# A change to a kernel

A Trainium2 kernel in raw Bass. Each change is traced through the code before it is run; then its result is given, and at the end why.

## The inputs

From the reference program:

~~~python
D_MODEL = 1024
BATCH = 1
SEQ = 256
DEPTH = 2
D_FF = 2816
DN_HEADS = 4
DN_HEAD_DIM = 128
DN_KEY_DIM = DN_HEADS * DN_HEAD_DIM
DN_VAL_DIM = DN_HEADS * DN_HEAD_DIM
DN_CONV = 4
DN_CHUNK = 64
CV_CHANNELS = 512
CV_KERNEL = 31
MLA_HEADS = 4
MLA_Q_LORA = 384
MLA_KV_LORA = 256
MLA_NOPE = 128
MLA_ROPE = 64
MLA_V = 128
ATTN_BLOCK = 128
ROPE_THETA = 10000.0
N_BRANCHES = 3
DEEPNORM_ALPHA = (2 * DEPTH) ** 0.25
DEEPNORM_BETA = (8 * DEPTH) ** -0.25
NORM_EPS = 1e-5
IN_SIZES = (DN_KEY_DIM, DN_KEY_DIM, DN_VAL_DIM, DN_VAL_DIM, DN_HEADS, DN_HEADS,
            2 * CV_CHANNELS, MLA_Q_LORA, MLA_KV_LORA, MLA_ROPE, N_BRANCHES * D_MODEL)
D_IN = sum(IN_SIZES)
N_MIXERS = 2
CONV_WIDTH = 3
ATTN_GROUPS = ((128, 1), (512, 4), (2048, 16))
N_GROUPS = len(ATTN_GROUPS)
HEADS_PER_GROUP = 5
HEAD_DIM = 64
ATTN_WIDTH = N_GROUPS * HEADS_PER_GROUP * HEAD_DIM
N_EXPERTS = 8
TOP_K = 2
D_FF_EXPERT = 2816
RMS_EPS = 1e-6
N_EVEN = (DEPTH + 1) // 2
N_ODD = DEPTH // 2
def setup_inputs(seed=0):
    out = dict(first_inputs(seed))
    for name, value in second_inputs(seed + 1).items():
        if name != "x":
            out[name + "_2"] = value
    return out
def setup_inputs(seed=0):
    import zlib
    import numpy as np
    out = dict(_drawn_inputs(seed))
    spreads = {}
    factors = {'b_gate': 8.0,
     'dn_a_log': 2.888,
     'dn_norm_w': 18.223,
     'cv_glu_b': 7.794,
     'cv_dw_b': 6.033,
     'cv_ln_g': 8.0,
     'cv_ln_b': 8.0,
     'cv_b_pw2': 4.579,
     'mla_q_norm_w': 8.0,
     'mla_kv_norm_w': 8.0}
    for name, (base, spread) in spreads.items():
        noise = np.random.default_rng([zlib.crc32(name.encode()), seed]).standard_normal(out[name].shape)
        drawn = base * np.exp(spread * noise) if base else spread * noise
        out[name] = jnp.asarray(drawn.astype(out[name].dtype))
    for name, factor in factors.items():
        out[name] = (out[name] * factor).astype(out[name].dtype)
    return out
~~~

## The kernel

This version passes the check below. Parts that the changes do not touch are left out, as marked.

~~~python
from contextlib import ExitStack
import numpy as np
import concourse.bass as bass
from concourse import mybir
F32 = mybir.dt.float32
F32R = mybir.dt.float32r
I32 = mybir.dt.int32
ALU = mybir.AluOpType
ACT = mybir.ActivationFunctionType
AX = mybir.AxisListType
P = 128
SEQ, D, DEPTH = 256, 1024, 2
# ... lines 13 to 116 left out
def build(nc, a, out):
    with ExitStack() as ctx:
# ... lines 119 to 149 left out
        ident = sb("ident", [P, P])
# ... lines 151 to 156 left out
        level = sb("level", [P, 6, P])
# ... lines 158 to 179 left out
        banks = ctx.enter_context(nc.psum_tensor("banks", [P, 8, 512], F32))
# ... lines 181 to 376 left out
        def expert_done(i, name, before=False):
            return i * E_LOADS + load_number(name) + 1 - (E_LOADS if before else 0)
        def expert_half(i, name, h, before=False):
# ... lines 380 to 409 left out
        def _(sp):
            def row(ap):
                return ap.to_broadcast([P, ap.shape[-1]])
# ... lines 413 to 622 left out
        def _(pool):
# ... lines 624 to 627 left out
            nc.gpsimd.memset(ident[:], 0.0)
            keep(ident[:], ALU.not_equal, [[-1, P]], 0, 1, 1.0)
            pool.drain().then_inc(const_ready, 1)
            for tile, value in ((ones, 1.0), (causal, 0.0), (prefix, 1.0), (strict, 1.0), (same, 1.0), (in_chunk, 0.0), (level, 1.0)):
# ... lines 632 to 638 left out
            for i in range(6):
                b = 1 << i
                m = P // (2 * b)
                tile = level[:, i, :].rearrange("p (m s r) -> p m s r", s=2, r=b)
# ... lines 643 to 656 left out
            for i in range(6):
                b = 1 << i
                nc.gpsimd.memset(level[:, i, :].rearrange("p (m s r) -> p m s r", s=2, r=b)[:, :, 1, :], 0.0)
            pool.drain().then_inc(const_ready, 1)
            for l in range(DEPTH):
                pool.wait_ge(z_taken, l + 1)
                z = z_tok.rearrange("p t (h v) -> p (t h) v", h=HEADS)
                nc.gpsimd.tensor_tensor(z, z, norm_row[:].rearrange("p (o v) -> p o v", o=1).to_broadcast([P, TT * HEADS, HD]),
# ... lines 665 to 672 left out
        mm = nc.tensor.matmul
        FIRST_BANK = 1
        def turn(out, tile):
            k = tile.shape[0]
            return nc.tensor.transpose(out, tile, ident[0:k, 0:k])
# ... lines 678 to 773 left out
                    mm(banks[:, 4, :], slot_x_parts[0][:, k, :], high[:, k, :], start=k == 0, stop=False)
                    mm(banks[:, 4, :], slot_x_parts[0][:, k, :], low[:, k, :], start=False, stop=False)
            for h in range(2):
                pe.wait_ge(x_low, FFNS * 2 + h + 1)
                for k in range(KD // 2 * h, KD // 2 * (h + 1)):
                    last = mm(banks[:, 4, :], slot_x_parts[1][:, k, :], high[:, k, :], start=False, stop=k == KD - 1)
                last.then_inc(expert_used, 1)
        def expert_in_pe(pe, i, name, bank, skipped=0):
            w = expert_parts(name)
            cols = expert_cols(int(name[1]))
            for h in range(2):
                pe.wait_ge(expert_lo, expert_half(i, name, h))
                for k in range(KD // 2 * h, KD // 2 * (h + 1)):
                    last = split_mm(banks[:, bank, 0:cols], [v[:, k, :] for v in slot_x_parts], [v[:, k, :] for v in w], k == 0, k == KD - 1)
                last.then_inc(expert_used, 1 if h else 1 + skipped)
        def expert_gate_pe(pe, i, s, step):
            pe.wait_ge(silu_done, step)
            expert_in_pe(pe, i, f"g{s}", 4)
        def expert_up_pe(pe, i, s, step, skipped=0):
            pe.wait_ge(unit_ready, step)
            expert_in_pe(pe, i, f"u{s}", 5, skipped)
        def expert_turn_pe(pe, s, step):
            pe.wait_ge(unit_ready, step + 2)
            for f in range(expert_cols(s) // P):
                last = turn(banks[:, 3, f * P:(f + 1) * P], ffn_tmp[:, E_WIDTH + f * P:E_WIDTH + (f + 1) * P])
            last.then_inc(turned, 1)
        def expert_down_pe(pe, i, s, step, skipped=0):
            pe.wait_ge(act_ready, step + 1)
            w = expert_parts(f"d{s}")
            blocks = expert_cols(s) // P
            def block(f, c):
                return split_mm(banks[:, c, :], [u[:, f, :] for u in slot_unit_parts], [v[:, f, c * 512:(c + 1) * 512] for v in w],
                                s == 0 and f == 0, s == E_STEPS - 1 and f == blocks - 1)
            if s == E_STEPS - 1:
                pe.wait_ge(expert_lo, expert_half(i, f"d{s}", 1))
                for c in range(2):
                    for f in range(blocks):
                        last = block(f, c)
                    if c == 0:
                        last.then_inc(down_done, 1)
                last.then_inc(expert_used, 2 + skipped)
            else:
                for h in range(2):
                    pe.wait_ge(expert_lo, expert_half(i, f"d{s}", h))
                    for f in range(blocks // 2 * h, blocks // 2 * (h + 1)):
                        for c in range(2):
                            last = block(f, c)
                    last.then_inc(expert_used, 1)
        def expert_pe(pe, i, final=False):
            at = E_AT + i * E_STEPS
            expert_gate_pe(pe, i, 1, at + 2)
            pe.wait_ge(weigh_ready, DEPTH + 2 + i + 1)
            pe.wait_ge(sum_done, i * 2 + 2)
            for t in range(TT):
                last = turn(banks[:, 2, t * P:(t + 1) * P], weigh[:, t, :])
            last.then_inc(weigh_turned, 1)
            expert_turn_pe(pe, 0, at)
            expert_up_pe(pe, i, 1, at + 2)
            expert_down_pe(pe, i, 0, at)
            for s in range(2, E_STEPS):
                expert_gate_pe(pe, i, s, at + s + 1)
                expert_turn_pe(pe, s - 1, at + s - 1)
                expert_up_pe(pe, i, s, at + s + 1)
                if s == E_STEPS - 2 and not final:
                    gather_pe(pe, i + 1)
                expert_down_pe(pe, i, s - 1, at + s - 1)
            expert_turn_pe(pe, E_STEPS - 1, at + E_STEPS - 1)
            if not final:
                pe.wait_ge(x_low, (i + 1 + FFNS) * 2 + 2)
                expert_gate_pe(pe, i, 0, at + E_STEPS + 1)
            expert_down_pe(pe, i, E_STEPS - 1, at + E_STEPS - 1, 2 if final else 0)
            if not final:
                expert_up_pe(pe, i, 0, at + E_STEPS + 1)
            pe.wait_ge(slots_split, DEPTH + i + 1)
            pe.wait_ge(weigh_taken, LOWS_END + i + 1)
            if not final:
                pe.wait_ge(x_ready, SECOND_END[1] + i + 2)
            for t in range(TT):
                for c in range(2):
                    bank = banks[:, (2, 6)[t] + c, :]
                    mm(bank, weighT[:, t, :], slot_out[:, c * 512:(c + 1) * 512], start=True, stop=False)
                    last = mm(bank.rearrange("p (a b) -> p a b", a=4), weighT[:, t, :], slot_rest(c), start=False, stop=True)
                last.then_inc(scattered, 1)
        def spin(bank, n):
            for _ in range(n):
                mm(banks[:, bank, :], ident[:], level[:, 0:4, :].rearrange("p i c -> p (i c)"), start=True, stop=True)
        def mod_pe(pe, m, columns, blocks=range(24)):
            pe.wait_ge(mod_summed, m + 1)
            for i, b in enumerate(blocks):
                last = mm(columns[:, i:i + 1], mod_sum[:, b * P:(b + 1) * P], ones[:, 0:1], start=True, stop=True)
            return last
        def turn_h(pe, done, fill=0, mod=None):
            for t in range(TT):
                if t == 1 and fill:
# ... lines 868 to 873 stand in the diff
                    if t == 1 and half == 0:
                        pe.wait_ge(norm_half, done // 2 + 1)
                    elif t == 1:
                        pe.wait_ge(norm_done, done + 2)
                    for j in range(4):
                        b = 4 * half + j
                        last = turn(banks[:, (6, 4)[t] + half, j * P:(j + 1) * P], H[:, t, b * P:(b + 1) * P])
                    last.then_inc(turned, 1)
            if mod is not None:
                mod_pe(pe, mod, banks[:, 0, 18:24], range(18, 24)).then_inc(mod_col_done, 1)
        act_fn = nc.scalar.activation
        def panel_high(act, n, s, landed_, done, tile, weights, high):
            act.wait_ge(landed_, (n + s) * 16 + 16)
            act.wait_ge(done, n + s + 1)
            for half in halves(tile):
                act_fn(weights[0][:, half, :], tile[:, half, :], ACT.Copy).then_inc(high, 1)
        def halves(tile):
            k = tile.shape[1] // 2
            return slice(0, k), slice(k, 2 * k)
        def gate_act(act, n, s):
            panel_high(act, n, s, gate_in, gate_done, gate_w, gate_parts, gate_high)
        def up_act(act, n, s):
            panel_high(act, n, s, up_in, up_done, up_w, up_parts, up_high)
        def down_act(act, n, s):
            panel_high(act, n, s, down_in, down_done, down_w, down_parts, down_high)
        def turned_tile(t):
            bank = (6, 4)[t]
            return banks[:, bank:bank + 2, :].rearrange("p h (j c) -> p (h j) c", j=4)
        def turned_act(act, before):
            act.wait_ge(turned, before + 2)
            act_fn(x_parts[0][:, :, 0:P], turned_tile(0), ACT.Copy).then_inc(x_high, 1)
            for half, done in ((slice(0, 4), x_half), (slice(4, 8), x_high)):
                act.wait_ge(turned, before + 2 + half.stop // 4)
                act_fn(x_parts[0][:, half, P:], turned_tile(1)[:, half, :], ACT.Copy).then_inc(done, 1)
        def x_high_act(act, x=x_parts, width=SEQ):
            for half in halves(HT):
                act_fn(x[0][:, half, :], HT[:, half, 0:width], ACT.Copy).then_inc(x_high, 1)
        def silu_act(act, n, s, width, bank=4):
            act.wait_ge(gate_done, n + s + 2)
            act.wait_ge(unit_ready, n + s + 1)
            act_fn(ffn_tmp[:, 0:width], banks[:, bank, 0:width], ACT.Silu).then_inc(silu_done, 1)
        def rest_act(act, dst, bank):
            act_fn(v3(ffn_tmp, dst, FB, SEQ), banks[:, bank:bank + FB, SEQ:], ACT.Copy).then_inc(rest_copied, 1)
        def ffn_act(act, n, last_down=last_down_parts):
            def step(s, first=False, final=False):
                if final or first:
                    silu_act(act, n, s, FB * SEQ, FIRST_BANK if first else 4)
                else:
                    act.wait_ge(gate_done, n + s + 2)
                    act.wait_ge(unit_ready, n + s + 1)
                    rest_act(act, 0, 4)
                if final:
                    panel_high(act, n, s, down_in, gate_done, down_w, last_down, down_high)
                else:
                    gate_act(act, n, s + 1)
                    if not first:
                        act.wait_ge(gate_added, wide_steps(n, s) + 1)
                        act_fn(ffn_tmp[:, 0:FB * SEQ], ffn_tmp[:, 0:FB * SEQ], ACT.Silu).then_inc(silu_done, 1)
                        act.wait_ge(up_done, n + s + 2)
                        rest_act(act, FB * SEQ, 6)
                    up_act(act, n, s + 1)
                    down_act(act, n, s)
                act.wait_ge(unit_ready, n + s + 2)
                act_fn((last_unit_parts if final else unit_parts)[0], act_t, ACT.Copy).then_inc(unit_high, 1)
            up_act(act, n, 0)
            step(0, first=True)
            with act.Fori(1, NS - 1) as s:
                step(s)
            step(NS - 1, final=True)
        def expert_high_act(act, i, name, skipped=0, which=(0, 1)):
            loads, own = slot_loads(name)
            extra = 1 if E_SLOT[name] in (E_SLOT["g0"], E_SLOT["u0"]) else 0
            tile, high = expert_tile(name), expert_high(name)
            at = E_ORDER.index(name) - 3
            whole = E_ORDER[at] in E_NARROW and name not in E_NARROW
            for h in which:
                half = halves(tile)[h]
                landed_half, base = ((expert_in, E_IN), (expert_in_second, [0] + [DEPTH] * 5))[h]
                act.wait_ge(landed_half[E_SLOT[name]], base[E_SLOT[name]] + (i * loads + own + extra) * 16 + 16)
                act.wait_ge(expert_used, expert_half(i, E_ORDER[at], 1 if whole else h, at < 0))
# ... lines 954 to 1005 left out
        def wide(ap, *dims):
            if len(dims) == 2:
                return ap.rearrange("p (a o) -> p a o", o=1).to_broadcast([P, *dims])
            return ap.rearrange("p (a b o) -> p a b o", b=dims[1], o=1).to_broadcast([P, *dims])
# ... lines 1010 to 1702 left out
        def mixer_vec(dve, l):
# ... lines 1704 to 1818 left out
            tt(lower.rearrange("p t h c -> p (t h) c"), lower.rearrange("p t h c -> p (t h) c"),
               one(strict[:]).to_broadcast([P, TT * HEADS, P]), ALU.mult)
            tt(qk.rearrange("p t h c -> p (t h) c"), qk.rearrange("p t h c -> p (t h) c"),
               one(prefix[:]).to_broadcast([P, TT * HEADS, P]), ALU.mult)
# ... lines 1823 to 1840 left out
            def part_vec(i):
                tt(part.rearrange("p t h c -> p (t h) c"), lower.rearrange("p t h c -> p (t h) c"),
                   level[:, i + 1:i + 2, :].to_broadcast([P, TT * HEADS, P]), ALU.mult).then_inc(part_ready, 1)
            inv8 = inv.rearrange("p t h c -> p (t h) c")
            tt(inv8, lower.rearrange("p t h c -> p (t h) c"), level[:, 0:1, :].to_broadcast([P, TT * HEADS, P]), ALU.mult)
            dve.drain()
            tt(inv8, one(ident[:]).to_broadcast([P, TT * HEADS, P]), inv8, ALU.subtract).then_inc(inv_start, 1)
# ... lines 1848 to 1943 left out
            nc.vector.tensor_reduce(o_sum, sq8, AX.X, ALU.add).then_inc(o_var, 1)
            dve.wait_ge(o_std, l + 1)
            nc.vector.reciprocal(o_scale, o_scale)
            dve.drain()
            tt(o8, o8, wide(o_scale, TT * HEADS, HD), ALU.mult)
            dve.drain()
            dve.wait_ge(z_scaled, l + 1)
            tt(o8, o8, z_tok.rearrange("p t (h c) -> p (t h) c", h=HEADS), ALU.mult).then_inc(o_ready, 1)
            for j in range(2, 4):
                cv_merge(j)
            low(26, 27)
            def merge(j, first_y, first_gate, bank):
                dve.wait_ge(y_done, l * 12 + first_y + j + 1)
                tt(branch, banks[:, bank + j, :].rearrange("p (a b) -> p a b", a=2), gates[:, first_gate + 2 * j:first_gate + 2 * j + 2, :], ALU.mult)
                dve.drain()
                m = merged[:, 2 * j:2 * j + 2, :]
                tt(m, m, branch, ALU.add).then_inc(y_merged, 1)
                dve.drain()
            dve.wait_ge(qv_done, l + 1)
            for t in range(TT):
                q = banks[:, 3, t * SEQ:(t + 1) * SEQ].rearrange("p (h c) -> p h c", h=HEADS)
                k = lora[:, t, QL + KVL:704].rearrange("p (o c) -> p o c", o=1)
                for heads, src, dsts in ((HEADS, q, (q_rot[:, t, :, :],)), (1, k, (k_rot[:, t, 0:1, :], k_rot[:, t, 1:2, :]))):
                    cos = cosine[:, 0, t:t + 1, :].to_broadcast([P, heads, HALF])
                    sin = sine[:, 0, t:t + 1, :].to_broadcast([P, heads, HALF])
                    at = (t * 5 + (0 if heads > 1 else 4)) * HALF
                    part_ = [rope_t[:, i, at:at + heads * HALF].rearrange("p (h c) -> p h c", h=heads) for i in range(4)]
                    x1, x2 = src[:, :, 0:HALF], src[:, :, HALF:]
                    tt(part_[0], x1, cos, ALU.mult)
                    tt(part_[1], x2, sin, ALU.mult)
                    tt(part_[2], x2, cos, ALU.mult)
                    tt(part_[3], x1, sin, ALU.mult)
                    dve.drain()
                    for dst in dsts:
                        tt(dst[:, :, 0:HALF], part_[0], part_[1], ALU.subtract)
                        tt(dst[:, :, HALF:], part_[2], part_[3], ALU.add)
            dve.drain().then_inc(q_rotated, 1)
            low(27, 28)
            for i in range(2):
                two = slice(2 * i, 2 * i + 2)
                out_low_vec(3 + i, oT_parts[1][:, two, :], banks[:, i, :].rearrange("p (h s) -> p h s", h=2), oT_parts[0][:, two, :])
            dve.wait_ge(score_done, l + 1)
            mask = one(causal[:]).to_broadcast([P, 2, P])
            for j in range(2):
                src = banks[:, 4 + 3 * j, 0:SEQ].rearrange("p (h c) -> p h c", h=2)
                tt(first_s[:, j::2, :], src, mask, ALU.add)
                src = banks[:, 5 + j, :].rearrange("p (h c) -> p h c", h=2)
                nc.vector.tensor_copy(second_s[:, j::2, 0:P], src[:, :, 0:P])
                tt(second_s[:, j::2, P:], src[:, :, P:], mask, ALU.add)
            dve.drain()
            nc.vector.tensor_reduce(s_max[:, 0:4], first_s, AX.X, ALU.max)
            nc.vector.tensor_reduce(s_max[:, 4:8], second_s, AX.X, ALU.max)
            dve.drain()
            ts(s_max, s_max, -MLA_SCALE, None, ALU.mult).then_inc(max_ready, 1)
            low(28, 29)
            merge(0, 4, 0, 0)
            dve.wait_ge(exp_ready, l + 1)
            nc.vector.reciprocal(s_sum, s_sum)
            dve.drain()
            tt(first_s, first_s, wide(s_sum[:, 0:4], HEADS, P), ALU.mult)
            tt(second_s, second_s, wide(s_sum[:, 4:8], HEADS, SEQ), ALU.mult).then_inc(prob_ready, 1)
            merge(1, 4, 0, 0)
            merge(2, 4, 0, 0)
            low(29, 30)
            merge(3, 4, 0, 0)
            for i in range(2):
                two = slice(2 * i, 2 * i + 2)
                out_low_vec(5 + i, moT_parts[1][:, two, :], banks[:, i, :].rearrange("p (h s) -> p h s", h=2), moT_parts[0][:, two, :])
            def merged_low(j):
                two = slice(2 * j, 2 * j + 2)
                out_low_vec(7 + j, merged_parts[1][:, two, :], merged[:, two, :], merged_parts[0][:, two, :])
            merge(0, 8, 2 * KD, 4)
            low(30, 31)
            merged_low(0)
            merge(1, 8, 2 * KD, 4)
            low(31, 32)
            merged_low(1)
            merge(2, 8, 2 * KD, 4)
            merge(3, 8, 2 * KD, 4)
            merged_low(2)
            merged_low(3)
            low(32, 34)
        NORMS = DEPTH * LN_LAYER
        NORM_SPINS = (0, 3, 3, 3)
        FFN2 = DEPTH * FFN_LAYER
        FFNS = 2 * DEPTH + 1
        PAIRS, TAKEN = DEPTH * 22, DEPTH * 23
        @block.tensor
        def _(pe):
            for s in (gate_done, up_done, down_done):
                pe.drain().then_inc(s, 1)
            pe.wait_ge(const_ready, 1)
            pe.wait_ge(setup_row, 112)
            pe.wait_ge(pos_ready, 1)
            turn(banks[:, 3, 0:P], rows[:, 0, :])
            turn(banks[:, 3, P:P + 32], rows[0:32, 1, :])
# ... lines 2040 to 2046 stand in the diff
                turn_h(pe, l * 6 + 4, fill=4)
                spin(0, 1)
                ffn_pe(pe, n + NS, l * 2 + 1, LAST_DOWN[l])
            pe.wait_ge(norm_done, DEPTH * 6 + 1)
            mod_pe(pe, 2 * DEPTH - 1, banks[:, 0, 0:24]).then_inc(mod_col_done, 1)
            def norm_pe(j):
                for t in range(TT):
                    if t == 1:
                        spin(1, NORM_SPINS[j])
                    pe.wait_ge(norm_done, 2 * (NORMS + 1 + j) + t + 1)
                    for q in range(4):
                        for half in range(2):
                            b = 2 * q + half
                            last = turn(banks[:, 4 + q, half * SEQ + t * P:half * SEQ + (t + 1) * P], normed[j][:, t, b * P:(b + 1) * P])
                        if t == TT - 1:
                            last.then_inc(turned, 1)
                pe.wait_ge(diag_ready, j + 1)
# ... lines 2064 to 2069 stand in the diff
                pe.wait_ge(panel_in[use % 2], landed_second(use))
                return panel[use % 2]
            def second_half_ready(q):
                pe.wait_ge(half_low, DEPTH * MIX_HALVES + q + 1)
                return second_half(q)[:0:-1]
            norm_pe(0)
            tile = v3(panel_ready(0), 0, KD, PANEL)
            for j in range(2):
                for half in range(2):
                    c = (2 * j + half) * P
                    for k in range(KD):
                        last = mm(banks[:, 4 + j, half * SEQ:(half + 1) * SEQ], tile[:, k, c:c + P], HT[:, k, :],
                                  start=k == 0, stop=k == KD - 1)
                last.then_inc(pair_done, 1)
            pe.wait_ge(mix_low, DEPTH + 1)
            for use in SECOND_COLUMNS:
                for j in range(2):
                    i = 2 * use + j
                    if i >= 4:
                        pe.wait_ge(pair_taken, TAKEN + i - 3)
                    weights = second_half_ready(2 * SECOND_SPLITS.index(use) + j)
                    for half in range(2):
                        for k in range(KD):
                            last = split_mm(banks[:, 4 + i % 4, half * SEQ:(half + 1) * SEQ], [w[:, k, half * P:(half + 1) * P] for w in weights],
                                            [v[:, k, :] for v in second_x_parts], k == 0, k == KD - 1)
                    last.then_inc(pair_done, 1)
            pe.wait_ge(grow_ready, 1)
            for i in range(2):
                tile = v3(panel_ready(6 + i), 0, 4, D)
                pe.wait_ge(conv_ready, 2 * i + 2)
                for t in range(TT):
                    for k in range(4):
                        for c in range(2):
                            last = mm(banks[:, 2 * t + c, :], conv_o[:, 4 * i + k, t * P:(t + 1) * P], tile[:, k, c * 512:(c + 1) * 512],
                                      start=i == 0 and k == 0, stop=i == 1 and k == 3)
                    if i == 1:
                        last.then_inc((tile_done, mix_done)[t], 1)
            norm_pe(1)
            ffn_pe(pe, FFN2, FFNS - 1)
            norm_pe(2)
            tile = v3(panel_ready(8), 0, KD, PANEL)
            for t in range(TT):
                for k in range(KD):
                    last = mm(banks[:, 4 + t, 0:PANEL], HT[:, k, t * P:(t + 1) * P], tile[:, k, :], start=k == 0, stop=k == KD - 1)
                last.then_inc(pair_done, 1)
            pe.wait_ge(mix_low, DEPTH + 2)
            for use in SECOND_ROWS:
                i = 2 * (use - 8)
                cols = SECOND_PANELS[use][1][0][4]
                if i >= 4:
                    pe.wait_ge(pair_taken, TAKEN + 8 + i - 2)
                for h in range(2):
                    weights = second_half_ready(2 * SECOND_SPLITS.index(use) + h)
                    for t in range(TT):
                        for j in range(4):
                            k = 4 * h + j
                            last = split_mm(banks[:, 4 + (i + t) % 4, 0:cols], [v[:, k, t * P:(t + 1) * P] for v in second_x_parts],
                                            [w[:, j, :] for w in weights], k == 0, k == KD - 1)
                        if h == 1:
                            last.then_inc(pair_done, 1)
                    if h == 0:
                        last.then_inc(half_used, 1)
            pe.wait_ge(pair_taken, TAKEN + 8 + 12)
            for t in range(TT):
                pe.wait_ge(a_rotated, t + 1)
                for q in range(8):
                    for half in range(2):
                        b = 2 * (q // 2) + half
                        n = min(P, AW - b * P)
                        c = (q % 2) * AW + b * P
                        last = turn(banks[0:n, q, half * SEQ + t * P:half * SEQ + (t + 1) * P], a_rot[:, t, c:c + n])
                    if t == TT - 1:
                        last.then_inc(a_turned, 1)
            for h in range(AH):
                if h >= 8:
                    pe.wait_ge(a_masked, h - 7)
                else:
                    pe.wait_ge(a_qk_ready, h // 2 + 1)
                    pe.wait_ge(a_k_ready, TT + h // 2 + 1)
                r, b = slice((h % 2) * AD, (h % 2 + 1) * AD), h // 2
                mm(banks[:, h % 8, 0:P], a_qT[r, b, 0:P], a_kT[r, b, 0:P], start=True, stop=True)
                mm(banks[:, h % 8, P:3 * P], a_qT[r, b, P:], a_kT[r, b, :], start=True, stop=True).then_inc(a_scored, 1)
            pe.wait_ge(a_masked, 8)
            spin(7, 4)
            pe.wait_ge(a_masked, AH)
            for h in range(AH + 1):
                if h < AH:
                    pe.wait_ge(a_exp, h + 1)
                    if h >= 4:
                        pe.wait_ge(a_pT_ready, h - 3)
                    for i in range(3):
                        last = turn(banks[:, 4 + h % 4, i * P:(i + 1) * P], a_s[:, h, i * P:(i + 1) * P])
                    last.then_inc(a_pT_done, 1)
                if h:
                    g = h - 1
                    pe.wait_ge(a_pT_ready, g + 1)
                    c = (g % 8) * AD
                    v = a_v[:, :, g * AD:(g + 1) * AD]
                    mm(banks[:, g // 8, c:c + AD], a_pT[:, g, 0, :], v[:, 0, :], start=True, stop=True)
# ... lines 2169 to 2174 stand in the diff
                    for half in range(2):
                        b = 2 * q + half
                        n = min(P, AW - b * P)
# ... lines 2178 to 2183 stand in the diff
                for k in range(KD):
                    n = min(P, AW - k * P)
                    for c in range(2):
                        last = mm(banks[:, 2 * t + c, :], a_oT[0:n, k, t * P:(t + 1) * P], tiles[k // 4][0:n, k % 4, c * 512:(c + 1) * 512],
                                  start=k == 0, stop=k == KD - 1)
                last.then_inc((tile_done, mix_done)[t], 1)
            norm_pe(3)
            for t in range(TT):
                for k in range(KD):
                    last = mm(banks[:, 6, t * NE:(t + 1) * NE], HT[:, k, t * P:(t + 1) * P], router[:, k, :], start=k == 0, stop=k == KD - 1)
            last.then_inc(route_done, 1)
            spin(5, 3)
            pe.wait_ge(chosen_ready, 1)
            for t in range(TT):
                mm(banks[:, 7, t * NE:(t + 1) * NE], prefix[:], chosen[:, t, :], start=True, stop=t == 0)
                if t:
                    mm(banks[:, 7, t * NE:(t + 1) * NE], ones[:], chosen[:, 0, :], start=False, stop=True)
            for t in range(TT):
                mm(banks[:, 7, 16:16 + NE], ones[:], chosen[:, t, :], start=t == 0, stop=t == TT - 1)
            mm(banks[:, 6, 0:P], ones[:], prefix[:], start=True, stop=True).then_inc(counted, 1)
            spin(5, 10)
            pe.wait_ge(plan_ready, 1)
            last_item = pe.value_load(plan[0:1, ITEMS:ITEMS + 1], min_val=3, max_val=ITEMS - 2)
            gather_pe(pe, 0, True)
            pe.wait_ge(silu_done, E_AT + 1)
            expert_gate_first(pe)
            expert_up_pe(pe, -1, 0, E_AT + 1, 2)
            with pe.Fori(0, last_item) as i:
                expert_pe(pe, i)
            expert_pe(pe, last_item, True)
        @block.scalar
        def _(act):
            act.drain().then_inc(silu_done, 1)
            act.wait_ge(setup_turned, 1)
            act_fn(mod_bias[:], banks[:, 3, 0:P], ACT.Copy)
            act_fn(misc_col[:, 0:8], banks[:, 3, P:P + 8], ACT.Silu)
            act_fn(misc_col[:, 8:32], banks[:, 3, P + 8:P + 32], ACT.Copy)
            act_fn(small[:, 320:324], banks[:, 3, 160:164], ACT.Copy).then_inc(col_ready, 1)
            for l in range(DEPTH):
                n = l * FFN_LAYER
                if l == 0:
                    gate_act(act, n, 0)
                turned_act(act, l * 12)
                if l:
                    mod_act(act, l * 2 - 1, banks[:, 0, 0:24])
                ffn_act(act, n)
                std_act(act, l * LN_LAYER + 1, 4 * LN_EPS, [0])
                ht_act(act, l * 12 + 4, 0)
                param_act(act, l)
                std_act(act, l * LN_LAYER + 1, 4 * LN_EPS, [1])
                ht_act(act, l * 12 + 4, 1)
                mixer_act(act, l)
                gate_act(act, n + NS, 0)
                std_act(act, l * LN_LAYER + 2, LN_EPS)
                turned_act(act, l * 12 + 8)
                ffn_act(act, n + NS, LAST_DOWN[l])
                if l + 1 < DEPTH:
                    gate_act(act, n + FFN_LAYER, 0)
                std_act(act, l * LN_LAYER + 3, 4 * LN_EPS)
            def rms_act(j, tiles=range(TT)):
                for t in tiles:
                    if j == 0:
                        act.wait_ge(norm_done, 2 * NORMS + t + 1)
                    else:
                        act.wait_ge(var_ready, (NORMS + j) * TT + t + 1)
                    act_fn(rms_square[j], H[:, t, :], ACT.Square, accum_out=moments[:, t, 1:2])
                    act.drain()
                    act_fn(spread[:, t, 0:1], moments[:, t, 1:2], ACT.Sqrt, scale=1.0 / D, bias=RMS_EPS).then_inc(std_ready, 1)
            def grow_act(j):
                act.wait_ge(grow_done, j + 1)
                for i in range(2):
                    last = act_fn(gate_row[:, i * 512:(i + 1) * 512], banks[:, 2 + i, :], ACT.Copy)
                last.then_inc(grow_ready, 1)
            def norm_act(j):
                for q in (0, 2):
                    act.wait_ge(turned, 4 * (NORMS + j) + q + 1)
                    for half in range(2):
                        b = 2 * q + half
                        last = act_fn(HT[:, b, :], banks[:, 4 + q, half * SEQ:(half + 1) * SEQ], ACT.Identity,
                                      scale=mod_scale[:, b:b + 1], bias=mod_col[:, 24 * j + b:24 * j + b + 1])
# ... lines 2264 to 2390 left out
        def _(dve):
# ... lines 2392 to 2400 left out
            def norm_start(j):
# ... lines 2402 to 2404 left out
                for b in range(KD):
                    last = ts(diag[:, b, :], ident[:], mod_col[:, 24 * j + 16 + b:24 * j + 17 + b], None, ALU.mult)
# ... lines 2407 to 2462 left out
            for g in (1, 2):
                r = DILATIONS[g]
                hot = mod_unit[:, KD * P + 16 * g:KD * P + 16 * g + r]
                nc.vector.tensor_reduce(hot, ident[:].rearrange("p (m r) -> p r m", r=r), AX.X, ALU.add)
# ... lines 2467 to 2469 left out
                nc.vector.tensor_copy(band[:, g, :, :].rearrange("p i (m r) -> p (i m) r", r=r),
                                      hot.rearrange("p (o r) -> p o r", o=1).to_broadcast([P, 3 * P // r, r]))
# ... lines 2472 to 2519 left out
            for t in range(TT):
# ... lines 2521 to 2524 left out
                cos = cosine[:, 1, t:t + 1, :].to_broadcast([P, 2 * AH, HALF])
                sin = sine[:, 1, t:t + 1, :].to_broadcast([P, 2 * AH, HALF])
# ... lines 2527 to 2558 left out
            for t in range(TT):
# ... lines 2560 to 2563 left out
                tt(a_up[:, t * AH:(t + 1) * AH].rearrange("p (g j) -> p g j", g=AG), low.rearrange("p (o j) -> p o j", o=1).to_broadcast([P, AG, AJ]),
# ... lines 2565 to 2576 left out
            for t in range(TT):
                tt(a_coef[:, t * AH:(t + 1) * AH].rearrange("p (g j) -> p g j", g=AG), a_up[:, t * AH:(t + 1) * AH].rearrange("p (g j) -> p g j", g=AG),
                   a_low[:, t * AJ:(t + 1) * AJ].rearrange("p (o j) -> p o j", o=1).to_broadcast([P, AG, AJ]), ALU.mult)
# ... lines 2580 to 2604 left out
            rank = r_rank.rearrange("p (o e) -> p o e", o=1).to_broadcast([P, TT, NE])
# ... lines 2606 to 2642 left out
            def by_item(ap):
                return ap.rearrange("p (i o) -> p i o", o=1).to_broadcast([P, ITEMS, NE])
            def by_expert(ap):
                return ap.rearrange("p (o e) -> p o e", o=1).to_broadcast([P, ITEMS, NE])
# ... lines 2647 to 2756 left out
~~~

## The check

Each version is built for the chip and then run in the instruction-level simulator with its race detector on. The run must end, and the outputs must be finite and agree with the reference within bounds. A version can fail by a data race, a semaphore race, a deadlock, NaN or inf, wrong values, a read of memory that it has not written, or a refusal by the build. The simulator fills memory that was never written with NaN and refuses most reads of bytes that still belong to an earlier tile.

## Change 1, to the kernel above

~~~diff
--- before.py
+++ after.py
@@ -868,6 +868,7 @@
                     spin(5, fill)
                 if t == 1 and mod is not None:
                     mod_pe(pe, mod, banks[:, 0, 0:18], range(18))
+                    spin(1, 1)
                 if t == 0:
                     pe.wait_ge(norm_done, done + 1)
                 for half in range(2):
@@ -2040,7 +2041,11 @@
             turn(banks[:, 3, 160:164], small[0:2 * TT, 192:192 + P]).then_inc(setup_turned, 1)
             for l in range(DEPTH):
                 n = l * FFN_LAYER
+                if l == 0:
+                    spin(2, 8)
                 turn_h(pe, l * 6, mod=l * 2 - 1 if l else None)
+                if l == 0:
+                    spin(2, 5)
                 ffn_pe(pe, n, l * 2)
                 pe.wait_ge(const_ready, 2)
                 mixer_pe(pe, l)
@@ -2064,6 +2069,8 @@
                 for i in range(2):
                     last = mm(banks[:, 2 + i, :], ones[:], diag[:, 4 * i:4 * i + 4, :].rearrange("p b c -> p (b c)"), start=True, stop=True)
                 last.then_inc(grow_done, 1)
+                if j == 1:
+                    spin(0, 4)
                 if j != 1:
                     pe.wait_ge(ht_ready, 4 * (DEPTH + 1 + j))
             def panel_ready(use):
@@ -2169,6 +2176,7 @@
                     mm(banks[:, 2 + g // 8, c:c + AD], a_pT[:, g, 1, :], v[:, 0, :], start=True, stop=False)
                     last = mm(banks[:, 2 + g // 8, c:c + AD], a_pT[:, g, 2, :], v[:, 1, :], start=False, stop=True)
             last.then_inc(a_o_done, 1)
+            spin(7, 4)
             for t in range(TT):
                 pe.wait_ge(a_o_ready, t + 1)
                 for q in range(4):
@@ -2178,6 +2186,7 @@
                         last = turn(banks[0:n, 4 + q, half * SEQ + t * P:half * SEQ + (t + 1) * P], a_o[:, t, b * P:b * P + n])
                     if t == TT - 1:
                         last.then_inc(a_oT_done, 1)
+            spin(0, 3)
             pe.wait_ge(a_oT_ready, 4)
             tiles = [v3(panel_ready(14 + i), 0, 4, D) for i in range(2)]
             for t in range(TT):
~~~

### Trace

1. Hunks in order.
 - `turn_h`: adds `spin(1, 1)` at t == 1 when `mod` is given; writes bank 1, reads `ident` and `level[:, 0:4, :]`.
 - Layer loop, l == 0: `spin(2, 8)` before `turn_h`, `spin(2, 5)` after it; bank 2, same two operands.
 - `norm_pe`, j == 1: `spin(0, 4)` after the `grow_done` increment; bank 0.
 - After `a_o_done`: `spin(7, 4)`; bank 7.
 - After the `a_oT_done` loop: `spin(0, 3)`; bank 0.
 No semaphore count changes.

2. Operand legality. `spin` issues `mm(banks[:, bank, :], ident[:], level[:, 0:4, :].rearrange(...), start=True, stop=True)`. Stationary is [128, 128], moving is 4·128 = 512 columns, and the output is 512 fp32 = 2048 bytes, one bank. The Trainium skill's PSUM page allows exactly that. Legal in every added call.

3. Hunk 1, bank 1. With l = 1, `turn_h(pe, 6, mod=1)` first waits at t = 0 on `norm_done >= 7`, then at t = 1 issues `mod_pe` into bank 0 and now one matmul into bank 1. Could the vector engine still be reading bank 1? If token tile 0 occupies banks 0 and 1, as `banks[:, 2 * t + c, :]` does in the later printed sections, its norm having finished covers both, and the existing write to bank 0 relies on the same wait. The layer FFN's own output code is left out, so this stays supported but not fully closed. `level` is old by then: PE has passed `const_ready, 2` in layer 0.

4. Hunk 2, first call. PE order before it: `pe.wait_ge(const_ready, 1)`, `pe.wait_ge(setup_row, 112)`, `pe.wait_ge(pos_ready, 1)`, the turns into bank 3, then `spin(2, 8)`. Who has written `ident` and `level` by then?
 Pool: `memset(ident)`, `keep(ident)`, `pool.drain().then_inc(const_ready, 1)` gives value 1. `ident` is closed.
 `level` comes after that: the loop with `(level, 1.0)`, then the `tile = level[:, i, :]` loop, then for i = 0..5 `nc.gpsimd.memset(level[:, i, :]...[:, :, 1, :], 0.0)`, and only then `pool.drain().then_inc(const_ready, 1)`, value 2.

5. Question: does another PE wait cover those Pool writes? `const_ready >= 1` is met before the first `level` memset. `setup_row` at 112 = 7·16 has the form of DMA completions, not Pool's memsets. `pos_ready` has its increment in left-out lines. Even if Pool raised it somewhere in lines 632-638 or 643-656, the final zeroing loop follows those lines, and between its six memsets and the drain there is no other increment. An increment at the start of Pool's work would be earlier still. So no printed wait before the spin is shown to stand for those last memsets, i = 0..3 of which fall inside `level[:, 0:4, :]`. `pe.wait_ge(const_ready, 2)` stands only after `ffn_pe(pe, n, l * 2)`.

6. Thus, as far as the printed lines show, PE reads `level[:, 0:4, :]` on its queue while Pool writes it on another, with nothing between. The overview page of the Trainium skill calls unsynchronised concurrent access to the same memory a real hazard, and engines run independently. If PE is early enough the bytes may also be unwritten, but the absence of ordering holds on every schedule. The product goes to bank 2 as a dummy, which does not remove the read.

7. Hunk 2, second call. `turn_h(pe, 0)` waits on `norm_done` 1 and 2 and `norm_half` 1. Whether the vector side had waited on `const_ready` 2 before these is in left-out lines; the same unordered pair may recur. Step 6 does not need it. Bank 2 at this point precedes the FFN's down matmuls on the same queue.

8. Hunk 3, bank 0. `norm_pe(1)` has waited `norm_done` for both tiles before `spin(0, 4)`, so tile 0's mix result in banks 0 and 1 has been normalised. The order with PE's own writes is program order. No fault found.

9. Hunk 4, bank 7. Earlier attention turns reach bank 7 through `4 + h % 4`, last at h = 11. AH = 15, so g runs to 14 and `pe.wait_ge(a_pT_ready, 15)` precedes the spin; copies out of bank 7 for h = 11 are done. The following turns into `4 + q` run later on the same engine. Closes.

10. Hunk 5, bank 0. Outputs for g = 0..7 sit in bank 0 and are consumed before `a_o_ready`; both t = 0 and t = 1 waits (1, 2) precede `spin(0, 3)`. The next mix matmul restarts bank 0 with `start=k == 0`. Closes as far as the printed lines go.

11. Weighing: the late spins have waits in front of them and reuse drained banks. `spin(2, 8)` in layer 0 stands behind `const_ready >= 1` only, while the `level` memsets end at `const_ready` 2. The forecast is that the race detector reports PE's read of `level` against Pool's memset. An unwritten-read report is the second possibility, dependent on timing.

Verdict before the run: it fails with a data race (chance of passing: 4 in 100).

### Result

The version failed with a data race.

~~~text
RaceCondition: Single-core race (core 0)
READ(level) without proper synchronization with prior op WRITE(level) which is Pool instruction #14, but this READ is only synchronized with Pool instructions through #7.
Prior Instruction I-1223 :  PL Memset out=[dt.float32@level_set:[[768, 128], [1, 768]]] mode=Const constant=1065353216 
Current Instruction I-1355 :  PE Matmult out=[dt.float32@banks_set+1024:[[4096, 128], [1, 512]]] in=[dt.float32@level_set:[[768, 128], [1, 512]], dt.float32@ident_set:[[128, 128], [1, 128]]] start_tensor_calc=True stop_tensor_calc=True tile_size=(128, 128) tile_position=(0, 0) 
~~~

## Trying a fix

Steps 4 to 6 found it. Write I-1223, Pool #14, fills `level` with 1065353216, the bits of 1.0; read I-1355 at `banks_set+1024`, 2·512, is bank 2. Its Pool order ends at #7. `spin(2, 5)` may repeat it; both early spins need an operand closed by `const_ready` 1.

~~~diff
--- before.py
+++ after.py
@@ -858,4 +858,8 @@
             for _ in range(n):
                 mm(banks[:, bank, :], ident[:], level[:, 0:4, :].rearrange("p i c -> p (i c)"), start=True, stop=True)
+        def spin_ident(bank, n):
+            for _ in range(n):
+                for c in range(4):
+                    mm(banks[:, bank, c * P:(c + 1) * P], ident[:], ident[:], start=True, stop=True)
         def mod_pe(pe, m, columns, blocks=range(24)):
             pe.wait_ge(mod_summed, m + 1)
@@ -2043,8 +2047,8 @@
                 n = l * FFN_LAYER
                 if l == 0:
-                    spin(2, 8)
+                    spin_ident(2, 8)
                 turn_h(pe, l * 6, mod=l * 2 - 1 if l else None)
                 if l == 0:
-                    spin(2, 5)
+                    spin_ident(2, 5)
                 ffn_pe(pe, n, l * 2)
                 pe.wait_ge(const_ready, 2)
~~~

Both early spins now read only `ident`, which `const_ready` 1 closes and the turns before them already read. Four outputs of 128 columns fill the same bank of 512, and no wait or count changes, so no deadlock can be added. The remaining risk is a fault that the first one hid: bank 1 in `turn_h`, or banks 0 and 7 in the later spins, whose readers stand partly in left-out lines. Chance of passing: 86 in 100.

The patched version passed the check.

The run shows that filler reading only `ident` needs no wait beyond those that already stand before it; it does not show whether the second call needed its replacement, and the patched version was not run on a chip. The patch cures the fault and adds no wait. It gives up the 512-column form of the 13 early matmuls, now 52 of 128 columns.

## Why change 1 failed

The deciding rule is that a read on one engine of what another engine writes needs a wait for an increment that comes after that write. It comes from the Trainium skill's overview page and the message. Before the change, `pe.wait_ge(const_ready, 2)` stood ahead of the printed spins.

The race would exist on a chip too. The product is only filler, and bank 2's next writer and readers are in left-out lines, so harm to an output is likely absent but not settled.

The trace in hindsight. The forecast before the first run was right, and steps 4 to 6 decided it. Step 5 argued from the final zeroing loop; the pair reported is the earlier 1.0 memset, which step 4 had listed. The message settles the doubt about `pos_ready` and `setup_row`: even with them, PE was ordered only through Pool #7. Step 7's possible second race is not settled, since the patched version moves that call to `ident` too. Steps 3, 8, 9 and 10 rested partly on left-out lines, and so did what step 7 says of bank 2. The patched version keeps the spins of steps 3, 8, 9 and 10, and it passed, so the check found no fault in them; no run tested any of them alone.

To carry over. When filler work is added to a kernel or moved earlier in it, list each operand it reads and check that the semaphore value already awaited comes after the last write of that operand, since one semaphore may release constants in stages.
